# Transformer-style blocks with attention, recurrent mixing and a routed eight-expert MoE

A Trainium2 kernel in Tile, and a series of changes to it. Each change is traced through the code, then its result is given.

Dense layers split each weight tile and each activation into a high and a low F32R part, and TensorE sums the products in PSUM, whose banks carry the tags `mm`, `sm` and `at`. In the expert stage `Ahead` streams weight chunks through `nc.sync.dma_start` into a ring of `act`, `tmp` and `raw` tiles, and `load_w` splits all but the `WHOLE` chunks of 64-slot experts into `hi` and `lo` slots. `experts` walks 8 experts of 7 blocks; each step runs `gate_up` for the current block, interleaved with `features` and `down` of the previous one, which accumulates in the two `at` banks `dn` until `combine` adds them to `R.xt`. Experts 2, 4 and 6 have 64 slots and use `BlockFew`, which places high parts in columns 0:64 and low parts in columns 64:128 of one stationary operand. Tile dependencies and slot releases order the engines, and a conditional second `experts` call takes tokens beyond the slots.

## The inputs

The reference program's inputs, by name, type and shape:

~~~text
x: float32 [1, 256, 1024]
p: float32 [1, 1, 256, 256]
g_pre: float32 [1, 1024]
w_in: float32 [1, 1024, 6272]
rel_bias: float32 [32, 8]
mu_shift: float32 [1, 2176]
w0: float32 [1, 512]
w_up: float32 [1, 64, 512]
a0: float32 [1, 512]
a_up: float32 [1, 64, 512]
k_k: float32 [1, 512]
k_a: float32 [1, 512]
r_k: float32 [1, 8, 64]
ln_x_w: float32 [1, 512]
ln_x_b: float32 [1, 512]
p_a: float32 [1, 512, 1024]
p_b: float32 [1, 512, 1024]
w_out: float32 [1, 1024, 1024]
g_post: float32 [1, 1024]
w_ple_up: float32 [1, 256, 1024]
w_ple_gate: float32 [1, 1024, 1024]
positions_2: int32 [1, 256]
mix_norm_2: float32 [2, 1024]
w_in_2: float32 [2, 1024, 2752]
q_a_norm_2: float32 [2, 384]
w_q_b_2: float32 [2, 384, 768]
kv_a_norm_2: float32 [2, 256]
w_kv_b_2: float32 [2, 256, 1024]
hg_lower_bounds_2: float32 [2, 512]
hg_out_norm_2: float32 [2, 128]
w_out_2: float32 [2, 1024, 1024]
ffn_norm_2: float32 [2, 1024]
dense_w_gate_2: float32 [1, 1024, 2816]
dense_w_up_2: float32 [1, 1024, 2816]
dense_w_down_2: float32 [1, 2816, 1024]
moe_router_2: float32 [1, 1024, 8]
moe_w_gate_2: float32 [1, 8, 1024, 3584]
moe_w_up_2: float32 [1, 8, 1024, 3584]
moe_w_down_2: float32 [1, 8, 3584, 1024]
final_norm_2: float32 [1024]
~~~

## The kernel

This version passes the check below. Parts that the changes do not touch are left out, as marked.

~~~python
import functools
import math
from contextlib import ExitStack
import numpy as np
import concourse.bass as bass
import concourse.tile as tile
from concourse import mybir
from concourse._compat import with_exitstack
RANK = [0, 1, 5, 2, 6, 3, 7, 4]
FEW = 5
SLOTS = [128 if r < FEW else 64 for r in RANK]
def shape_constants():
    f = np.float32
    i = np.arange(128)
    out = {}
    ident = np.eye(128, dtype=f)
    blk64 = (i[:, None] // 64 == i[None, :] // 64).astype(f)
    swap = ident[:, (i // 64) * 64 + (i % 64 + 32) % 64]
    anti = ident[::-1].copy()
    s, t = np.meshgrid(np.arange(64), np.arange(64), indexing="ij")
    ll = np.tile(np.concatenate([(s <= t).astype(f), (s < t).astype(f)], 1), (2, 1))
    tm, tmt = [], []
    for m in (1, 2, 4, 8, 16, 32):
        blk = (s // (2 * m) == t // (2 * m)) & (s // m % 2 == 0) & (t // m % 2 == 1)
        tmt.append(np.tile(blk.astype(f), (2, 1)))
        tm.append(np.tile(blk.T.astype(f), (2, 1)))
    eye64 = np.tile(np.eye(64, dtype=f), (2, 1))
    out["c1"] = np.concatenate([ident, blk64, anti, ll, eye64] + tm + tmt, 1)
    S, T = np.meshgrid(i, i, indexing="ij")
    level = lambda m: (S // (2 * m) == T // (2 * m)) & (S // m % 2 == 0) & (T // m % 2 == 1)
    hg = [level(m).astype(f) for m in (1, 2, 4, 8, 16)]
    causal = np.where(T <= S, f(0), f(-1e30))
    inv = (10000.0 ** (-np.arange(0, 64, 2) / 64.0)).astype(f)
    rope = np.stack([np.tile(inv, 4), np.where(i % 64 < 32, f(-1), f(1))], 1).astype(f)
    out["c2"] = np.concatenate([swap, causal] + hg + [rope], 1)
    order = np.concatenate([i, i % 64, 7 - np.arange(8) + 1e5 * (np.arange(8) == 0), np.arange(8), RANK, SLOTS])
    out["c3"] = np.concatenate([(S < T).astype(f), np.tile(order.astype(f), (128, 1))], 1)
# ... lines 38 to 49 left out
def columns(inputs, names):
    return np.ascontiguousarray(np.concatenate([np.asarray(inputs[n]).reshape(-1, 128) for n in names], 0).T)
# ... lines 52 to 60 left out
def column_of(shapes, names):
    at, n = {}, 0
    for s in names:
        at[s] = n
        n += int(np.prod(shapes[s])) // 128
    return at, n
F32 = mybir.dt.float32
F32R = mybir.dt.float32r
I32 = mybir.dt.int32
AF = mybir.ActivationFunctionType
ALU = mybir.AluOpType
AX = mybir.AxisListType
PSUM = bass.MemoryType.PSUM
P, T = 128, 256
WT = 1024
AHEAD = 1000
HL = 6
PARTED = 4
NA = 25
NR = 4
NB = 6
NH = 7
EPS, EPSGN = 1e-6, 64e-5
class Builder:
    def __init__(self, ctx, tc, a):
        self.ctx, self.tc, self.nc, self.a = ctx, tc, tc.nc, a
        pool = lambda name, bufs, **k: ctx.enter_context(tc.tile_pool(name=name, bufs=bufs, **k))
        self.cp = pool("const", 1)
        self.wr = pool("weights", NR)
        self.ap = pool("acts", NA)
        self.sp = pool("small", 2)
        self.ps = pool("psum", 3, space=PSUM)
        self.dr = pool("scratch", 1, space=bass.MemoryType.DRAM)
        self.queue = []
        self.uid = 0
    def name(self, s):
        self.uid += 1
        return f"{s}_{self.uid}"
    def act(self, s="a", dt=F32, n=WT):
        return self.ap.tile([P, n], dt, tag="a", name=self.name(s))
    def act4(self, s="a", dt=F32):
        return self.act(s, dt).rearrange("p (k t) -> p k t", t=T)
    def tmp(self, s="b", dt=F32):
        return self.ap.tile([P, 1024], dt, tag="b", name=self.name(s), bufs=NB)
    def tmp4(self, s="b", dt=F32):
        return self.tmp(s, dt).rearrange("p (k t) -> p k t", t=T)
    def raw(self, s="raw", dt=F32):
        return self.wr.tile([P, WT], dt, tag="raw", name=self.name(s))
    def half(self, s="h", n=64, dt=F32):
        t = self.ap.tile([P, 512], dt, tag="h", name=self.name(s), bufs=NH)
        return t.rearrange("p (i t) -> p i t", t=n)
    def small(self, n, s="s", bufs=None, dt=F32):
        return self.sp.tile([P, n], dt, tag=f"{s}{n}", name=self.name(s), bufs=bufs)
    def mm(self):
        return self.ps.tile([P, 512], F32, tag="mm", name=self.name("mm"))
    def sm(self):
        return self.ps.tile([P, 512], F32, tag="sm", name=self.name("sm"))
    def at(self):
        return self.ps.tile([P, 512], F32, tag="at", name=self.name("at"), bufs=2)
    def later(self, *gens, ahead=0):
        line = list(gens)
        self.queue.append((line, ahead))
        return line
    def after(self, line, gen, ahead=0):
        if line:
            line.append(gen)
            return line
        return self.later(gen, ahead=ahead)
    def fill(self, n=1):
        for _ in range(n):
            for entry in list(self.queue):
                line, ahead = entry
                while line:
                    try:
                        if ahead:
                            with self.tc.high_priority(offset=ahead):
                                next(line[0])
                        else:
                            next(line[0])
                        break
                    except StopIteration:
                        line.pop(0)
                if not line:
                    self.queue.remove(entry)
    def drain(self):
        while self.queue:
            self.fill()
    def run(self, gen, per=1):
        for _ in gen:
            self.fill(per)
    def load_w(self, src, kc, n, spread=None, raw=None, ready=False):
        nc = self.nc
        if raw is None:
            raw = self.raw()
        hi = self.wr.tile([P, WT], F32R, tag="hi", name=self.name("hi"), bufs=HL)
        lo = self.wr.tile([P, WT], F32R, tag="lo", name=self.name("lo"), bufs=HL)
# ... lines 157 to 165 left out
        return spread(r3, hi, lo)
    def wsrc(self, w, r0, kc, c0, n):
        return w[r0:r0 + P * kc, c0:c0 + n].rearrange("(k p) n -> p k n", p=P)
    def pass3(self, out, wh, wl, xh, xl, first, last):
        mm = self.nc.tensor.matmul
        mm(out, wh, xh, start=first, stop=False)
        mm(out, wh, xl, start=False, stop=False)
        mm(out, wl, xh, start=False, stop=last)
    def span(self, x, kcs, w, c0, nts, bank, k0, kk, load=None, first=None, last=None):
        xh, xl = x
        gw = nts * P
# ... lines 177 to 185 left out
    def banks(self, nts):
        return [self.mm().rearrange("p (a t) -> p a t", t=T) for _ in range((nts + 1) // 2)]
    def dense(self, x, kcs, w, c0, n, evac, step=256, load=None):
        steps, g0 = [], 0
        while g0 < n:
            steps.append((g0, min(step if isinstance(step, int) else step[min(len(steps), len(step) - 1)], n - g0)))
            g0 += steps[-1][1]
        for g0, gn in steps:
            nts = gn // P
            banks = self.banks(nts)
            kstep = min(kcs, WT // (nts * P))
            for k0 in range(0, kcs, kstep):
                self.span(x, kcs, w, c0 + g0, nts, banks, k0, min(kstep, kcs - k0), load)
                if k0 + kstep < kcs:
                    yield
            for b, bank in enumerate(banks):
                nn = min(2, nts - 2 * b)
                evac(g0 // P + 2 * b, nn, bank[:, :nn, :])
            yield
    def dense_late(self, x, kcs, w, n, evac, wait=3, order=(0, 1)):
        half = kcs // 2
        groups = []
        def part(g, banks, i):
            self.span(x, kcs, w, g * T, 2, banks, order[i] * half, half, first=i == 0, last=i == 1)
        def end(g, banks):
            part(g, banks, 1)
            evac(2 * g, 2, banks[0])
        for g in range(n // T):
            if len(groups) == wait:
                end(*groups.pop(0))
                yield
# ... lines 217 to 240 left out
    def setup(self):
# ... lines 242 to 244 left out
        v1, v2 = cp.tile([P, n1], F32, name="vec1"), cp.tile([P, n2], F32, name="vec2")
# ... lines 246 to 249 left out
        self.ones = cp.tile([P, P], F32, name="ones")
        nc.vector.memset(self.ones, 1.0)
        warm(self, self.ones[0:1, 0:1], AF.Sigmoid)
        self.ident = cp.tile([P, P], F32, name="ident")
        nc.scalar.dma_start(self.ident, a["c1"][:, :P])
        nc.scalar.dma_start(v2, a["vec2"])
        self.eps6 = cp.tile([P, 1], F32, name="eps6")
        nc.vector.memset(self.eps6, EPS)
        self.epsgn = cp.tile([P, 1], F32, name="epsgn")
# ... lines 259 to 263 left out
    def rstds(self, groups, s):
        n = Norm(self, [g[1] for g in groups], s)
        for i, (parts, _) in enumerate(groups):
            for p in parts:
                for k in range(0, p.shape[1], 2):
                    n.add(p[:, k:min(k + 2, p.shape[1]), :], i)
        return n.finish()
    def spread(self, inv, heads, width, bank=None):
        nc = self.nc
        per = P // width
# ... lines 274 to 283 left out
        return out
    def head_inv(self, sq, heads, width, scale, bias, newton=True, floor=None):
        nc = self.nc
        per = P // width
# ... lines 288 to 301 left out
        return inv
    def rsqrt(self, out, x, scale, bias, newton):
        nc = self.nc
        if newton:
            nc.vector.tensor_scalar(out, x, scale, bias, op0=ALU.mult, op1=ALU.add)
            self.newton(out)
        else:
            nc.scalar.activation(out, x, AF.Sqrt, bias={EPS: self.eps6, EPSGN: self.epsgn}[bias], scale=scale)
            nc.vector.reciprocal(out, out)
    def newton(self, x):
        V = self.nc.vector
# ... lines 313 to 316 left out
        for i in range(3):
            V.tensor_mul(t, y, y)
            V.scalar_tensor_tensor(t, t, -0.5, x, op0=ALU.mult, op1=ALU.mult)
            V.scalar_tensor_tensor(x if i == 2 else y, t, 1.5, y, op0=ALU.add, op1=ALU.mult)
    def split(self, parts, gain=None, s="x"):
        nc = self.nc
        hs, ls = [], []
        k0 = 0
        for p in parts:
            k = p.shape[1]
            h, l = self.act4(s + "h", F32R), self.act4(s + "l", F32R)
            if gain is None:
                for j in range(0, k, 2):
                    js = slice(j, min(k, j + 2))
                    nc.scalar.copy(h[:, js, :], p[:, js, :])
                    nc.vector.tensor_sub(l[:, js, :], p[:, js, :], h[:, js, :].bitcast(F32))
            else:
                for j in range(k):
                    g = gain(k0 + j)
                    nc.scalar.activation(h[:, j, :], p[:, j, :], AF.Copy, scale=g)
                    nc.vector.scalar_tensor_tensor(l[:, j, :], p[:, j, :], g, h[:, j, :].bitcast(F32),
                                                   op0=ALU.mult, op1=ALU.subtract)
            k0 += k
            hs.append(h)
            ls.append(l)
        return (lambda k: hs[k // 4][:, k % 4, :]), (lambda k: ls[k // 4][:, k % 4, :])
    @staticmethod
    def bc(r, n):
        return r[:, None, :].to_broadcast([P, n, r.shape[-1]])
# ... lines 346 to 354 left out
def busy(B, l, r, n):
    ps = B.at()
    for _ in range(n):
        B.nc.tensor.matmul(ps[:, :r.shape[-1]], l, r, start=True, stop=True)
def warm(B, x, func):
    w = B.small(2, "warm")
    B.nc.scalar.activation(w[0:1, 0:1], x, AF.Square)
    B.nc.scalar.activation(w[0:1, 1:2], w[0:1, 0:1], func)
class Norm:
    def __init__(self, B, nfeat, s="rstd"):
        self.B, self.nfeat, self.s, self.acc = B, nfeat, s, [None] * len(nfeat)
    def add(self, x, i=0):
        B, nc = self.B, self.B.nc
        k = x.shape[1]
        sq = B.half("sq", T)[:, :k, :]
        nc.scalar.activation(sq, x, AF.Square)
        if self.acc[i] is None:
            self.acc[i] = sq
        else:
            acc = self.acc[i][:, :k, :]
            nc.vector.tensor_add(acc, acc, sq)
# ... lines 376 to 389 left out
class Normed:
    def __init__(self, B, X, gain):
        self.B, self.X, self.gain = B, X, gain
        self.h, self.l = [], []
        self.norm = Norm(B, [1024])
        self.x = (lambda k: self.h[k // 4][:, k % 4, :]), (lambda k: self.l[k // 4][:, k % 4, :])
    def pair(self, k0):
        return self.X[k0 // 4][:, k0 % 4:k0 % 4 + 2, :]
    def split(self, k0):
        B, nc = self.B, self.B.nc
        if k0 % 4 == 0:
            self.h.append(B.act4("uh", F32R))
            self.l.append(B.act4("ul", F32R))
        x = self.pair(k0)
        for j in range(2):
            g, h, l = self.gain(k0 + j), self.x[0](k0 + j), self.x[1](k0 + j)
            nc.scalar.activation(h, x[:, j, :], AF.Copy, scale=g)
            nc.vector.scalar_tensor_tensor(l, x[:, j, :], g, h.bitcast(F32), op0=ALU.mult, op1=ALU.subtract)
    def stat(self, k0):
        self.norm.add(self.pair(k0))
    def chunk(self, k0):
        self.split(k0)
        self.stat(k0)
    def finish(self):
        self.rt, self.r = self.norm.finish()[0]
def silu2(B, x):
    for k in range(0, x.shape[1], 2):
        t, y = B.half("silu", T), x[:, k:k + 2, :]
        B.nc.scalar.activation(t, y, AF.Tanh, scale=0.5)
        B.nc.vector.scalar_tensor_tensor(y, t, 1.0, y, op0=ALU.add, op1=ALU.mult)
AT1 = 300
KAPPA = math.exp(-0.5)
def residual_in(B):
    X = [B.act4("X"), B.act4("X")]
    def loads():
        for k in range(0, 8, 2):
            B.nc.sync.dma_start(X[k // 4][:, k % 4:k % 4 + 2, :], B.a["x_f"][:, k:k + 2, :])
            yield
    return X, loads()
# ... lines 429 to 439 left out
def bias_strips(B):
    nc, a = B.nc, B.a
    rel = B.sp.tile([33, 8], F32, tag="rel", name="rel", bufs=1)
# ... lines 443 to 450 left out
    d = B.dr.tile([8, 384], F32, name="strips")
# ... lines 452 to 454 left out
def attention(B, q, k, va, y):
    nc = B.nc
    for h in range(8):
# ... lines 458 to 463 left out
        yield from softmax_pv(B, [(q[hs, h // 2, :], k[hs, h // 2, :])], (B.anti, hank[:, h % 2, :]),
                              [va[:, j, h * 64:(h + 1) * 64] for j in range(2)], hs, y[hs, h // 2, :], None)
def softmax_pv(B, qk, bias, vs, rows, out, causal, scale=1.0, bank=None):
    nc = B.nc
    bank = bank or B.at
# ... lines 469 to 508 left out
def rwkv(B, R, K, V, wd, Y):
    nc, v = B.nc, B.v1
    mm = nc.tensor.matmul
    H = (slice(0, 64), slice(64, 128))
# ... lines 513 to 601 left out
def rwkv_core(B, ar, bk, V, e1, Y):
    nc = B.nc
    mm = nc.tensor.matmul
    H = (slice(0, 64), slice(64, 128))
# ... lines 606 to 609 left out
    LM = lambda i, h: lmb[i // 4][:, h * 512 + (i % 4) * P:h * 512 + (i % 4 + 1) * P]
# ... lines 611 to 642 left out
    def each(fn):
        ps = i8(B.sm())
        for i in range(8):
            for h in range(2):
                fn(ps[rows(h), i, :], i, h)
        return ps
    b3 = lambda m, n=8: m[:, None, :].to_broadcast([m.shape[0], n, 64])
    Tm, Tt = B.half("T"), B.half("Tt")
    AT = lambda i, h: LM(i, h)[rows(h), 64:128]
# ... lines 652 to 680 left out
    PC = e1.rearrange("p h (c t) -> p (h c) t", t=64)[:, :, 63:64]
# ... lines 682 to 687 left out
    S = {1: iv(N0, 0)}
# ... lines 689 to 698 left out
    def y_of(o, i, h):
        hp, c = divmod(i, 4)
        mm(o, tav[h][:, i, :], LM(i, h)[:, 0:64], start=True, stop=c == 0)
        if c:
            mm(o, S[c][rows(h), hp, :], RW[rows(h), i, :], start=False, stop=True)
    nc.scalar.copy(Y.rearrange("p h (c t) -> p (h c) t", t=64), each(y_of))
    yield
def block1(B, start):
# ... lines 707 to 709 left out
    N = Normed(B, X, lambda k: v("g_pre", k))
# ... lines 711 to 726 left out
    def plain(dst):
        return lambda nt, n, ps: nc.vector.tensor_mul(dst[:, nt:nt + n, :], ps, B.bc(N.r, n))
# ... lines 729 to 748 left out
    def scaled_q(nt, n, ps):
        nc.vector.scalar_tensor_tensor(q[:, nt:nt + n, :], ps, 0.125, B.bc(N.r, n), op0=ALU.mult, op1=ALU.mult)
# ... lines 751 to 758 left out
    def gate_ya():
        silu2(B, za)
        nc.vector.tensor_mul(ya, ya, za)
        yield
# ... lines 763 to 774 left out
    def first(nt, n, ps):
        o = ga[nt // 4][:, nt % 4:nt % 4 + n, :]
        nc.vector.scalar_tensor_tensor(o, o, 1.0, ps, op0=ALU.add, op1=ALU.mult)
    def second(nt, n, ps):
        o = gb[nt // 4][:, nt % 4:nt % 4 + n, :]
        nc.vector.scalar_tensor_tensor(o, o, 1.0, ps, op0=ALU.add, op1=ALU.mult)
        oa = ga[nt // 4][:, nt % 4:nt % 4 + n, :]
        nc.vector.tensor_add(oa, oa, o)
# ... lines 783 to 822 left out
PER = 2
HAHEAD = 0
def start2(B):
# ... lines 826 to 830 left out
    lb = cp.tile([P, 8], F32, name="lb")
# ... lines 832 to 949 left out
def hgrn_out(B, l, A0, A1, iv, out):
# ... lines 951 to 968 left out
    yield
def mixer(B, l, X, N, done, ahead=lambda: None):
    nc, a, v = B.nc, B.a, B.v2
    mm = nc.tensor.matmul
# ... lines 973 to 976 left out
    def plain(dst):
        return lambda nt, n, ps: nc.vector.tensor_mul(dst[:, nt:nt + n, :], ps, B.bc(rstd, n))
# ... lines 979 to 987 left out
    def load_kv(k0, kk):
        def spread(r3, hi_, lo_):
            m = kk * 384
            h3, l3 = (t[:, :m].rearrange("p (k n) -> p k n", k=kk) for t in (hi_, lo_))
            for d, n, s in ((0, 320, 0), (320, 64, 256)):
                nc.scalar.copy(h3[:, :, d:d + n], r3[:, :, s:s + n])
                nc.vector.tensor_sub(l3[:, :, d:d + n], r3[:, :, s:s + n], h3[:, :, d:d + n].bitcast(F32))
            return h3, l3
        return B.load_w(B.wsrc(w, k0 * P, kk, 384, 320), kk, 320, spread)
# ... lines 997 to 1004 left out
        def spread(r3, hi_, lo_):
            r4 = r3[:, 0, :].rearrange("p (h n) -> p h n", n=192)
            for s0, s1, d0 in ((0, 128, 0), (128, 192, 512)):
                h3, l3 = (t[:, d0:d0 + 4 * (s1 - s0)].rearrange("p (h n) -> p h n", h=4) for t in (hi_, lo_))
                nc.scalar.copy(h3, r4[:, :, s0:s1])
                nc.vector.tensor_sub(l3, r4[:, :, s0:s1], h3.bitcast(F32))
            return hi_[:, None, :768], lo_[:, None, :768]
        return B.load_w(B.wsrc(a["w_q_b_2"][l], k0 * P, 1, 0, 768), 1, 768, spread)
    def qout(nt, n, ps):
        dst = qn[:, nt:nt + n, :] if nt < 4 else qpe
        nc.vector.tensor_mul(dst, ps, B.bc(rq, n))
        if nt == 4:
            with B.tc.high_priority(offset=AHEAD):
                rope(B, qpe)
# ... lines 1019 to 1041 left out
    for i in range(2):
        nc.scalar.activation(vt[:, i, :], outs[i], AF.Copy, scale=rkt[:, i:i + 1])
    B.fill(PER)
    B.run(B.dense(cqs, 3, None, 0, 768, qout, step=768, load=load_q), PER)
    ao = B.act4("ao")
    def head(h):
        hs = slice(64 * (h % 2), 64 * (h % 2) + 64)
        return softmax_pv(B, [(qn[:, h, :], kn[:, h, :]), (qpe[hs, h // 2, :], kpe[hs, :])], None,
                          [vt[:, j, h * P:(h + 1) * P] for j in range(2)], slice(0, P), ao[:, h, :], B.causal,
                          192 ** -0.5, (B.at, B.sm)[h // 2])
    def heads():
        yield from together(*(head(h) for h in range(4)))
        if l:
            warm(B, ao[0:1, 3, 0:1], AF.Sqrt)
    B.later(heads(), ahead=AHEAD)
    oh, ol = B.act4("oh", F32R), B.act4("ol", F32R)
    def gate(nt, n, ps):
        while line:
            B.fill()
        s = slice(nt, nt + n)
        plain(hg)(nt, n, ps)
        silu2(B, hg[:, s])
        nc.vector.tensor_mul(ro[:, s], ro[:, s], hg[:, s])
        nc.scalar.copy(oh[:, s], ro[:, s])
        nc.vector.tensor_sub(ol[:, s], ro[:, s], oh[:, s].bitcast(F32))
    B.run(B.dense(xs, 8, w, 2240, 512, gate), PER)
    ahead()
    B.drain()
    rh, rl = (lambda k: oh[:, k, :]), (lambda k: ol[:, k, :])
    ah, al = B.split([ao], s="o")
    ahead()
    os_ = (lambda k: ah(k) if k < 4 else rh(k - 4)), (lambda k: al(k) if k < 4 else rl(k - 4))
    B.run(B.dense_late(os_, 8, a["w_out_2"][l], 1024, residual(B, X, done), order=(1, 0)))
def residual(B, X, done=None):
    def f(nt, n, ps):
        x = X[nt // 4][:, nt % 4:nt % 4 + n, :]
        B.nc.vector.tensor_add(x, ps, x)
        if done:
            done(nt)
    return f
def ffn(B, X, N, done):
# ... lines 1083 to 1086 left out
    FF = 2816
    hh = [B.act4("hh", F32R) for _ in range(6)]
    hl = [B.act4("hl", F32R) for _ in range(6)]
    for g0 in range(0, FF, 256):
        G = B.half("G", T)
        def gate(nt, n, ps, G=G):
            nc.vector.tensor_mul(G, ps, B.bc(r, n))
            nc.scalar.activation(G, G, AF.Silu)
        def up(nt, n, ps, G=G, g=g0 // 256):
            t = B.half("t", T)
            nc.vector.tensor_mul(t, ps, B.bc(r, n))
            nc.vector.tensor_mul(t, t, G)
            s = slice(2 * (g % 2), 2 * (g % 2) + 2)
            nc.scalar.copy(hh[g // 2][:, s, :], t)
            nc.vector.tensor_sub(hl[g // 2][:, s, :], t, hh[g // 2][:, s, :].bitcast(F32))
        B.run(B.dense(xs, 8, a["dense_w_gate_2"][0], g0, 256, gate))
        B.run(B.dense(xs, 8, a["dense_w_up_2"][0], g0, 256, up))
    warm(B, hh[5][0:1, 1, 0:1].bitcast(F32), AF.Sqrt)
    hid = (lambda k: hh[k // 4][:, k % 4, :]), (lambda k: hl[k // 4][:, k % 4, :])
    B.run(B.dense(hid, 22, a["dense_w_down_2"][0], 0, 1024, residual(B, X, done)))
E, FF, CAP = 8, 3584, 128
BUSY = 8
PRE = 8,6,2,4,4,4
BLOCKS = 7
WHOLE = 1,
DOWNS = (), (), (0,), (1, 2, 3)
def expert_loads(B, who):
    a = B.a
    gate_up, down = a["moe_gu"], a["moe_w_down_2"][0]
    of = lambda w, e: w[e] if who[e] is None else w[bass.ds(who[e], 1)][0]
    def downs(i, k):
        e, g = divmod(i, BLOCKS)
        yield i + 1, e, ("d", g, k), B.wsrc(of(down, e), g * 512 + k * P, 1, 0, 1024), 1, 1024
    last = E * BLOCKS - 1
    for i in range(last + 1):
        e, g = divmod(i, BLOCKS)
        for k in range(4):
            for j, key in enumerate("gu"):
                yield i, e, (key, g, 2 * k), of(gate_up, e)[g, k, j].rearrange("p (k n) -> p k n", k=2), 2, 512
            for kd in DOWNS[k] if i else ():
                yield from downs(i - 1, kd)
    for n in range(2):
        for k in (0, 2):
            yield last + 1, e, ("d", g, n, k), B.wsrc(of(down, e), g * 512 + k * P, 2, n * 512, 512), 2, 512
class Ahead:
    def __init__(self, B, ring=(), slots=None):
        self.B, self.slots = B, slots
        self.who = [None] * E
        self.loads = expert_loads(B, self.who)
        self.keys, self.tiles, self.ring, self.parted, self.his = [], {}, list(ring), set(), []
    def fetch(self, n=1, place=None, load=None):
        for _ in range(n):
            i, e, key, src, kc, w = load or next(self.loads)
            at = place or self.ring.pop(0)
            while i >= BLOCKS and not place and at != self.B.act:
                at = self.ring.pop(0)
            self.ring.append(at)
            raw = at("ring")[:, :WT]
            view = raw.rearrange("p (k n) -> p k n", k=kc)
            self.B.nc.sync.dma_start(view, src)
            if self.slots and self.slots[e] < P and key[0] == "d" and key[2] in WHOLE:
                self.tiles[e, key] = lambda view=view: view
                continue
            self.keys.append((e, key))
            self.tiles[e, key] = functools.partial(self.B.load_w, src, kc, w, raw=raw, ready=True)
    def split(self, n=1):
        for _ in range(n):
            key = self.keys.pop(0)
            parts = self.tiles[key]()
            self.tiles[key] = lambda parts=parts: parts
            self.parted.add(key)
            self.his.append(parts[0])
    def get(self, key):
        while key not in self.tiles:
            self.fetch()
        while key in self.keys:
            self.split()
        self.parted.discard(key)
        while len(self.parted) < PARTED:
            if self.keys:
                self.split()
                continue
            load = next(self.loads, None)
            if load is None:
                break
            self.fetch(load=load)
        return self.tiles.pop(key)()
class Router:
    def __init__(self, B, X):
        nc, a = B.nc, B.a
        self.B, self.X = B, X
        c3, c3r = B.half("c3", 512)[:, 0, :416], B.half("c3r", 256, F32R)[:, 0, :]
        nc.sync.dma_start(c3, a["c3"])
        self.iota, self.iota2 = c3[:, 128:256], c3[:, 256:384]
        self.tie, self.eid, self.ranks, self.slots = (c3[:, 384 + 8 * i:392 + 8 * i] for i in range(4))
        self.before, self.each = (c3r[:, s:s + P] for s in (0, 128))
        nc.vector.tensor_copy(self.before, c3[:, 0:128])
        nc.vector.tensor_copy(self.each, B.ones)
        rw = B.small(64, "rw", bufs=1)
        nc.sync.dma_start(rw.rearrange("p (k e) -> p k e", e=E), a["moe_router_2"][0].rearrange("(k p) e -> p k e", p=P))
        r3 = rw.rearrange("p (k e) -> p k e", e=E)
        nc.vector.tensor_mul(r3, r3, B.v2("ffn_norm_2", 8, 8)[:, :, None].to_broadcast([P, 8, E]))
        self.rw = rw
        self.xt = self.ht = self.acc = None
        self.ss = B.small(8, "ss", bufs=1).rearrange("p (t k) -> p t k", t=2)
    def chunk(self, k0):
        B, nc = self.B, self.B.nc
# ... lines 1194 to 1198 left out
        for i in range(2):
            k = k0 + i
            for tt in range(2):
                ts = slice(tt * P, tt * P + P)
                mm(self.acc[:, tt * E:(tt + 1) * E], x[:, i, ts], self.rw[:, k * E:(k + 1) * E],
                   start=k == 0 and tt == 0, stop=k == 7 and tt == 1)
        pt = B.sm().rearrange("p (t i n) -> p t i n", t=2, i=2)
        for tt in range(2):
            for i in range(2):
                nc.tensor.transpose(pt[:, tt, i, :], x[:, i, tt * P:tt * P + P], B.ident)
        for tt in range(2):
            x = pt[:, tt].rearrange("p i n -> p (i n)")
            h, l = (y[:, k0 * P:(k0 + 2) * P] for y in self.ht[tt])
            nc.scalar.copy(h, x)
            nc.vector.tensor_sub(l, x, h.bitcast(F32))
        for tt in range(2):
# ... lines 1215 to 1217 left out
    def finish(self):
# ... lines 1219 to 1222 left out
        W = B.small(192, "route", bufs=1)
        self.gates, self.gates0 = (B.small(32, s, bufs=1).rearrange("p (t e g) -> p t e g", t=2, g=2)
                                   for s in ("gates", "gates0"))
        t3 = lambda i: W[:, 16 * i:16 * i + 16].rearrange("p (t e) -> p t e", e=E)
        L, idx, key, oh1, oh2, L2, g1, pos, p1 = (t3(i) for i in range(9))
        s2 = lambda i: W[:, 144 + 2 * i:146 + 2 * i]
        m1, m2, i1, z, za, zb = (s2(i) for i in range(6))
# ... lines 1230 to 1234 left out
        def first(l, m, oh):
            V.tensor_reduce(m, l, axis=AX.X, op=ALU.max)
            V.tensor_tensor(key, l, b8(m), op=ALU.is_equal)
            V.tensor_mul(key, idx, key)
            V.tensor_reduce(i1, key, axis=AX.X, op=ALU.min)
            V.tensor_tensor(oh, idx, b8(i1), op=ALU.is_equal)
        first(L, m1, oh1)
        V.scalar_tensor_tensor(L2, oh1, -3e38, L, op0=ALU.mult, op1=ALU.add)
        first(L2, m2, oh2)
        mr = B.small(16, "mask", bufs=1, dt=F32R)
        mask = mr.rearrange("p (t e) -> p t e", e=E)
        V.tensor_add(mask, oh1, oh2)
# ... lines 1247 to 1254 left out
        O = B.small(208, "order", bufs=1)
# ... lines 1256 to 1266 left out
        def turns(out, x):
            for t in range(2):
                V.tensor_mul(prod[:, t], sel, rows(x[:, t]))
            V.tensor_reduce(out, prod, axis=AX.X, op=ALU.add)
# ... lines 1271 to 1277 left out
        def gating():
# ... lines 1279 to 1299 left out
            V.tensor_scalar(over, over, 0.0, None, op0=ALU.max)
            self.most = B.small(1, "cnt", bufs=1, dt=I32)
            V.tensor_reduce(self.most, over, axis=AX.X, op=ALU.max)
        self.gating = gating
    def residual(self):
        B = self.B
        self.xt = [B.act("xt") for _ in range(2)]
        for x, (h, l) in zip(self.xt, self.ht):
            B.nc.vector.tensor_add(x, h.bitcast(F32), l.bitcast(F32))
def dispatch(B, R, pair, pos, gates, slots, out):
    nc = B.nc
    mm = nc.tensor.matmul
    D = B.half("D", 512, F32R)[:, 0, :].rearrange("p (t s) -> p t s", t=2)
# ... lines 1313 to 1316 left out
    if R.gating:
        R.gating()
        R.gating = None
    place = lambda: (B.tmp, B.raw)[pair % 2]("xh", F32R)
    xh = [[place().rearrange("p (k s) -> p k s", s=T) for _ in range(2)] for _ in range(2)]
    out["xh"] = xh
    for k2 in range(4):
        ps = (B.at if pair == 0 and k2 > 1 else B.sm)().rearrange("p (k s) -> p k s", s=T)
        for i in range(2):
            k = k2 * 2 + i
# ... lines 1327 to 1330 left out
        for i in range(2):
            k = k2 * 2 + i
            g = B.v2("ffn_norm_2", 8 + k)
            h, l = (xh[half][k // 4][:, k % 4, :] for half in range(2))
            nc.scalar.activation(h, ps[:, i, :], AF.Copy, scale=g)
            few = [slots[2 * pair + j] < P for j in range(2)]
            if not any(few):
                nc.vector.scalar_tensor_tensor(l, ps[:, i, :], g, h.bitcast(F32), op0=ALU.mult, op1=ALU.subtract)
                continue
            for j in range(2):
                s = slice(j * P + 64 * few[j], (j + 1) * P)
# ... lines 1342 to 1346 left out
    for j in range(2):
        for tt in range(2):
            mm(pg[:, 2 * j:2 * j + 2], D[:, tt, j * P:(j + 1) * P].bitcast(F32), gates[:, tt, 2 * pair + j, :],
               start=tt == 0 and j == 0, stop=tt == 1 and j == 1)
    sg = B.small(4, "sg", bufs=3)
    nc.vector.tensor_copy(sg, pg[:, 0:4])
    out["sg"] = sg
    yield
    pt = B.sm()
    for j in range(2):
        for tt in range(2):
            nc.tensor.transpose(pt[:, j * T + tt * P:j * T + (tt + 1) * P], D[:, tt, j * P:(j + 1) * P].bitcast(F32), B.ident)
    DT = B.half("DT", 512, F32R)[:, 0, :].rearrange("p (e t) -> p e t", e=2)
    nc.vector.tensor_copy(DT, pt.rearrange("p (e t) -> p e t", e=2))
    out["DT"] = DT
    yield
class Block:
    def __init__(self, B, e, g, S, ahead):
        self.B, self.e, self.g = B, e, g
        self.j, self.ahead = e % 2, ahead
        self.xh, self.inv = S["xh"], S["sg"][:, 2 * self.j + 1:2 * self.j + 2]
        self.get = lambda *key: ahead.get((e, key))
        self.G, self.U = B.mm(), B.mm()
    def x(self, half, k):
        return self.xh[half][k // 4][:, k % 4, self.j * P:(self.j + 1) * P]
    def gate_up(self, k0):
        mm = self.B.nc.tensor.matmul
        G, U = self.G, self.U
        gh, gl = self.get("g", self.g, k0)
        uh, ul = self.get("u", self.g, k0)
        for k in range(2):
            f, l = k0 + k == 0, k0 + k == 7
            x0, x1 = self.x(0, k0 + k), self.x(1, k0 + k)
            mm(G, x0, gh[:, k, :], start=f, stop=False)
            mm(G, x0, gl[:, k, :], start=False, stop=False)
            mm(U, x0, uh[:, k, :], start=f, stop=False)
            mm(U, x0, ul[:, k, :], start=False, stop=False)
            mm(G, x1, gh[:, k, :], start=False, stop=l)
            mm(U, x1, uh[:, k, :], start=False, stop=l)
    def evict(self):
        nc, s = self.B.nc, self.B.half("hs", 512)[:, 0, :]
        nc.scalar.activation(s, self.G, AF.Silu, scale=self.inv)
        nc.vector.scalar_tensor_tensor(s, self.U, self.inv, s, op0=ALU.mult, op1=ALU.mult)
        self.s = s
    def features(self):
        B, nc = self.B, self.B.nc
        pt = B.sm()
        for i in range(4):
            nc.tensor.transpose(pt[:, i * P:(i + 1) * P], self.s[:, i * P:(i + 1) * P], B.ident)
        self.hh, self.hl = B.half("hh", P, F32R), B.half("hl", P, F32R)
        p4 = pt.rearrange("p (k s) -> p k s", s=P)
        nc.scalar.copy(self.hh, p4)
        nc.vector.tensor_sub(self.hl, p4, self.hh.bitcast(F32))
    def down(self, dn, k):
        mm = self.B.nc.tensor.matmul
        wh, wl = self.get("d", self.g, k)
        f, l = self.g == 0 and k == 0, self.g == BLOCKS - 1 and k == 3
        for n in range(2):
            c = slice(n * 512, n * 512 + 512)
            mm(dn[n], self.hh[:, k, :], wh[:, 0, c], start=f, stop=False)
            mm(dn[n], self.hh[:, k, :], wl[:, 0, c], start=False, stop=False)
            mm(dn[n], self.hl[:, k, :], wh[:, 0, c], start=False, stop=l)
    def down_last(self, dn):
        mm = self.B.nc.tensor.matmul
        for n in range(2):
            for k0 in (0, 2):
                wh, wl = self.get("d", self.g, n, k0)
                for i in range(2):
                    mm(dn[n], self.hh[:, k0 + i, :], wh[:, i, :], start=False, stop=False)
                    mm(dn[n], self.hl[:, k0 + i, :], wh[:, i, :], start=False, stop=False)
                    mm(dn[n], self.hh[:, k0 + i, :], wl[:, i, :], start=False, stop=k0 + i == 3)
class BlockFew(Block):
    def gate_up(self, k0):
        mm = self.B.nc.tensor.matmul
        G, U = self.G, self.U
        gh, gl = self.get("g", self.g, k0)
        uh, ul = self.get("u", self.g, k0)
        for k in range(2):
            f, l = k0 + k == 0, k0 + k == 7
            x = self.x(0, k0 + k)
            mm(G, x, gh[:, k, :], start=f, stop=False)
            mm(G, x, gl[:, k, :], start=False, stop=l)
            mm(U, x, uh[:, k, :], start=f, stop=False)
            mm(U, x, ul[:, k, :], start=False, stop=l)
    def evict(self):
        nc = self.B.nc
        hi, inv = self.ahead.his[-2], self.B.small(1, "inv", bufs=2)
        nc.scalar.activation(inv, hi[:, 0, 0:1].bitcast(F32), AF.Identity, scale=0.0, bias=self.inv)
        self.s = [self.B.half(s, 512)[:, 0, :] for s in ("hs", "hu")]
        for s, ps in zip(self.s, (self.G, self.U)):
            nc.scalar.activation(s, ps, AF.Copy, scale=inv)
    def features(self):
        B, nc = self.B, self.B.nc
        f = B.half("hf", 512)[:, 0, :].rearrange("p (a k s) -> p a k s", a=2, s=64)
        for a, x in enumerate(self.s):
            pt = B.sm()
            for i in range(4):
                nc.tensor.transpose(pt[:, i * P:(i + 1) * P], x[:, i * P:(i + 1) * P], B.ident)
            nc.vector.tensor_reduce(f[:, a], pt.rearrange("p (k c s) -> p k s c", c=2, s=64), axis=AX.X, op=ALU.add)
        nc.scalar.activation(f[:, 0], f[:, 0], AF.Silu)
        nc.vector.tensor_mul(f[:, 0], f[:, 0], f[:, 1])
        self.f = f[:, 0]
        self.hh = B.half("hh", P, F32R)
        nc.scalar.copy(self.hh[:, :, 0:64], self.f)
        nc.vector.tensor_sub(self.hh[:, :, 64:128], self.f, self.hh[:, :, 0:64].bitcast(F32))
    def down(self, dn, k):
        mm = self.B.nc.tensor.matmul
        w = self.get("d", self.g, k)
        f, l = self.g == 0 and k == 0, self.g == BLOCKS - 1 and k == 3
        for n in range(2):
            c = slice(n * 512, n * 512 + 512)
            if k in WHOLE:
                mm(dn[n][0:64, :], self.f[:, k, :], w[:, 0, c], start=False, stop=False)
            else:
                mm(dn[n], self.hh[:, k, :], w[0][:, 0, c], start=f, stop=False)
                mm(dn[n], self.hh[:, k, :], w[1][:, 0, c], start=False, stop=l)
def combine(B, R, j, S, dn, last=None):
    nc = B.nc
    mm = nc.tensor.matmul
    DT, sg = S["DT"], S["sg"][:, 2 * j:2 * j + 1]
    yh, yl = B.tmp("yh", F32R), B.tmp("yl", F32R)
    for n in range(2):
        s = slice(n * 512, n * 512 + 512)
        nc.scalar.activation(yh[:, s], dn[n], AF.Copy, scale=sg)
        nc.vector.scalar_tensor_tensor(yl[:, s], dn[n], sg, yh[:, s].bitcast(F32), op0=ALU.mult, op1=ALU.subtract)
    yield
    for n in range(2):
        for tt in range(2):
            s = slice(n * 512, n * 512 + 512)
            ps = B.sm()
            mm(ps, DT[:, j, tt * P:(tt + 1) * P], yh[:, s], start=True, stop=False)
            mm(ps, DT[:, j, tt * P:(tt + 1) * P], yl[:, s], start=False, stop=True)
            nc.vector.tensor_add(R.xt[tt][:, s], R.xt[tt][:, s], ps)
            if last is not None:
                last.part(tt, n)
    yield
class Finish:
    def __init__(self, B, xt, gain):
        self.B, self.xt, self.gain = B, xt, gain
        self.o = [B.act("o") for _ in range(2)]
        self.ss = B.small(4, "fss", bufs=1)
    def part(self, tt, n):
        B, nc = self.B, self.B.nc
# ... lines 1490 to 1493 left out
        if n == 0:
            return
        nc.vector.tensor_mul(o[:, :512], self.xt[tt][:, :512], self.gain[:, :512])
        nc.vector.tensor_add(ss[:, 0:1], ss[:, 0:1], ss[:, 1:2])
        nc.scalar.activation(ss[:, 0:1], ss[:, 0:1], AF.Sqrt, bias=B.eps6, scale=1.0 / 1024)
        nc.vector.reciprocal(ss[:, 0:1], ss[:, 0:1])
        nc.scalar.activation(o[:, :512], o[:, :512], AF.Copy, scale=ss[:, 0:1])
        nc.vector.scalar_tensor_tensor(o[:, s], self.xt[tt][:, s], ss[:, 0:1], self.gain[:, s], op0=ALU.mult, op1=ALU.mult)
        (nc.scalar if tt else nc.sync).dma_start(B.a["out"][0, tt * P:(tt + 1) * P, :], o)
def experts(B, R, pos, gates, slots, gain, ahead):
    S, nxt = {}, None
    coming = dispatch(B, R, 0, pos, gates, slots, S)
    for _ in range(5):
        next(coming)
    prev = left = None
    for i in range(E * BLOCKS):
        e, g = divmod(i, BLOCKS)
        if g == 0 and e and e % 2 == 0:
            S = nxt
        if g == 0 and e % 2 and e + 1 < E:
            nxt = {}
            coming = dispatch(B, R, e // 2 + 1, pos, gates, slots, nxt)
        b = (Block if slots[e] == P else BlockFew)(B, e, g, S, ahead)
        for k in range(4):
            b.gate_up(2 * k)
            if k == 0 and prev is not None:
                prev.features()
            if k == 1 and g == 1:
                if left is not None:
                    for _ in left:
                        pass
                dn = [B.at() for _ in range(2)]
            if k == 3:
                b.evict()
            if prev is not None:
                if k == 2 and prev.g == 0:
                    prev.dn = dn
                for kd in DOWNS[k]:
                    prev.down(prev.dn, kd)
        if e == 0 and g == 4 and R.xt is None:
            R.residual()
        if coming is not None and (e or g):
            next(coming, None)
        if prev is not None and prev.g == BLOCKS - 1:
            left = combine(B, R, prev.j, prev.S, dn)
            next(left)
        b.S, b.dn = S, None if g == 0 else dn
        prev = b
    warm(B, prev.s[0:1, 0:1], AF.Sqrt)
    prev.features()
    prev.down_last(dn)
    for _ in combine(B, R, prev.j, S, dn, Finish(B, R.xt, gain())):
        pass
def moe(B, R, ahead):
    nc, a = B.nc, B.a
    R.finish()
    def gain():
        g, f = B.raw("gfin"), a["final_norm_2"]
        nc.sync.dma_start(g, bass.AP(tensor=f.tensor, offset=f.offset, ap=[[0, P], [1, 1024]]))
        return g
    for q in range(1, E):
        ahead.who[q] = nc.values_load(R.who[0:1, q:q + 1], engines=(mybir.EngineType.SP,), min_val=0, max_val=E - 1,
                                      skip_runtime_bounds_check_because="the sum of a one-hot row times 0 .. 7")
    experts(B, R, R.pos, R.gates, SLOTS, gain, ahead)
    most = nc.values_load(R.most[0:1, 0:1], min_val=0, max_val=256)
    with B.tc.If(most > 0):
        pos2 = B.small(16, "pos2", bufs=1).rearrange("p (t e) -> p t e", e=E)
        nc.vector.tensor_sub(pos2, R.pos0, R.cap[:, None, :].to_broadcast([P, 2, E]))
        experts(B, R, pos2, R.gates0, [P] * E, gain, Ahead(B, [B.act] * 10))
def program(B):
# ... lines 1564 to 1569 left out
    pre = Ahead(B, slots=SLOTS)
    steps = iter((lambda: pre.fetch(PRE[0], B.act), lambda: (pre.fetch(PRE[1], B.act), pre.fetch(PRE[2], B.tmp))))
    R = Router(B, X)
    mixer(B, 1, X, n1, R.chunk, lambda: next(steps)())
    pre.fetch(PRE[3], B.raw)
    pre.split(PRE[4])
    pre.fetch(PRE[4])
    pre.fetch(PRE[5], B.act)
    moe(B, R, pre)
@with_exitstack
def kernel_body(ctx: ExitStack, tc: tile.TileContext, a):
    B = Builder(ctx, tc, a)
    program(B)
_OUTS = [((1, 256, 1024), "float32")]
def kernel(**inputs):
# ... lines 1585 to 1592 left out
    for name, x in host.items():
        x = _np.ascontiguousarray(x)
        arrays[f"in_{name}_dram"] = x
        a[name] = nc.dram_tensor(f"in_{name}_dram", x.shape, _mybir.dt.from_np(x.dtype), kind="ExternalInput").ap()
    shape, dtype = _OUTS[0]
    a["out"] = nc.dram_tensor("out_0_dram", shape, _mybir.dt.from_np(_np.dtype(dtype)), kind="ExternalOutput").ap()
# ... lines 1599 to 1603 left out
~~~

## The check

Each version is built for the chip and then run in the instruction-level simulator with its race detector on. The run must end, and the outputs must be finite and agree with the reference within bounds. A version can fail by a data race (a PSUM bank conflict among them), a semaphore race, a deadlock, NaN or inf, wrong values, a read of memory that it has not written, or a refusal by the build. The simulator fills memory that was never written with NaN and refuses most reads of bytes that still belong to an earlier tile. Tile gives a tile its slot at its first write; tiles of one tag take their slots in the order in which the code first writes them, while other ready work may be reordered; a deadlock over slots is found when the kernel is built.

## Change 1, to the kernel above

~~~diff
--- before.py
+++ after.py
@@ -1154,22 +1154,11 @@
             key = self.keys.pop(0)
             parts = self.tiles[key]()
             self.tiles[key] = lambda parts=parts: parts
-            self.parted.add(key)
-            self.his.append(parts[0])
     def get(self, key):
         while key not in self.tiles:
             self.fetch()
         while key in self.keys:
             self.split()
-        self.parted.discard(key)
-        while len(self.parted) < PARTED:
-            if self.keys:
-                self.split()
-                continue
-            load = next(self.loads, None)
-            if load is None:
-                break
-            self.fetch(load=load)
         return self.tiles.pop(key)()
 class Router:
     def __init__(self, B, X):
@@ -1363,7 +1352,7 @@
 class Block:
     def __init__(self, B, e, g, S, ahead):
         self.B, self.e, self.g = B, e, g
-        self.j, self.ahead = e % 2, ahead
+        self.j = e % 2
         self.xh, self.inv = S["xh"], S["sg"][:, 2 * self.j + 1:2 * self.j + 2]
         self.get = lambda *key: ahead.get((e, key))
         self.G, self.U = B.mm(), B.mm()
@@ -1430,11 +1419,9 @@
             mm(U, x, ul[:, k, :], start=False, stop=l)
     def evict(self):
         nc = self.B.nc
-        hi, inv = self.ahead.his[-2], self.B.small(1, "inv", bufs=2)
-        nc.scalar.activation(inv, hi[:, 0, 0:1].bitcast(F32), AF.Identity, scale=0.0, bias=self.inv)
         self.s = [self.B.half(s, 512)[:, 0, :] for s in ("hs", "hu")]
         for s, ps in zip(self.s, (self.G, self.U)):
-            nc.scalar.activation(s, ps, AF.Copy, scale=inv)
+            nc.scalar.activation(s, ps, AF.Copy, scale=self.inv)
     def features(self):
         B, nc = self.B, self.B.nc
         f = B.half("hf", 512)[:, 0, :].rearrange("p (a k s) -> p a k s", a=2, s=64)
~~~

The change removes the read-ahead loop and the `parted` and `his` bookkeeping from `Ahead`, and lets `BlockFew.evict` scale by `self.inv` directly instead of through a copied `inv` tile. Two things are to be checked: whether the `sg` tile behind `self.inv` still holds the current pair's values at every `evict`, and whether on-demand `fetch` and `split` calls in `get` obtain ring, `hi` and `lo` slots without deadlock.

`sg = B.small(4, "sg", bufs=3)` is written once per `dispatch`, and `experts` runs four of them: pair 0 before the loop, pairs 1, 2 and 3 from block 0 of experts 1, 3 and 5. In the first call only the fourth needs an old slot, pair 0's. The last reader of that slot is the first part of `combine` for expert 1, run by `next(left)` at `i` = 14, while pair 3 starts at `i` = 35. `BlockFew` serves experts 2, 4 and 6 and is built with their own `S`. The removed activation computed 0.0 times `hi` plus `self.inv`, so the scale is the same number.

`expert_loads` yields its `g`, `u` and `d` keys in the order in which `gate_up` and `down` ask for them. After the untouched `PRE` prefetch, `get` therefore fetches and splits only the key it returns. `pre.split(PRE[4])` fills 4 of the 6 `hi` and `lo` slots; later, one `gate_up` holds two pairs and one `down` holds one. A new ring tile or pair waits only for instructions that stand earlier in the code, so no circle can close.

Verdict: it passes the check.

Result: the version passed the check.

## Change 2, to the kernel above

~~~diff
--- before.py
+++ after.py
@@ -1421,13 +1421,11 @@
         G, U = self.G, self.U
         gh, gl = self.get("g", self.g, k0)
         uh, ul = self.get("u", self.g, k0)
-        for k in range(2):
-            f, l = k0 + k == 0, k0 + k == 7
-            x = self.x(0, k0 + k)
-            mm(G, x, gh[:, k, :], start=f, stop=False)
-            mm(G, x, gl[:, k, :], start=False, stop=l)
-            mm(U, x, uh[:, k, :], start=f, stop=False)
-            mm(U, x, ul[:, k, :], start=False, stop=l)
+        for ps, h, lo in ((G, gh, gl), (U, uh, ul)):
+            for k in range(2):
+                x = self.x(0, k0 + k)
+                mm(ps, x, h[:, k, :], start=k0 + k == 0, stop=False)
+                mm(ps, x, lo[:, k, :], start=False, stop=k0 + k == 7)
     def evict(self):
         nc = self.B.nc
         hi, inv = self.ahead.his[-2], self.B.small(1, "inv", bufs=2)
~~~

The change reorders the matmuls of `BlockFew.gate_up` so that all those into `G` for both values of `k` come before all those into `U`. Two things are to be checked: whether the `start` and `stop` flags still open and close each accumulation in `G` and `U` exactly once, and whether `gh`, `gl`, `uh` and `ul` keep their `hi` and `lo` slots until their last matmul.

`G` and `U` are two `B.mm()` tiles of [P, 512] fp32, 2 KiB per partition each, one bank apiece, so a start in `U` clears nothing in `G`. A block calls `gate_up` with `k0` = 0, 2, 4 and 6, and each call puts four matmuls into each bank: 16 per bank. `start=k0 + k == 0` is true once, on the first `h`; `stop=k0 + k == 7` is true once, on the last `lo`. Within a bank the sequence stays `h`, `lo` for `k` = 0 and then for `k` = 1, so even the order of the sums is kept.

Both `get` calls stand before the loops. Each discards its key from `parted` and refills that set to `PARTED = 4`, so the gate pair, the up pair and four read-ahead pairs are live: 6, which is `HL`. The next split is traced in a later `get`, behind all eight matmuls of this call. Issuing `U` after `G` lets the gate pair be released earlier; no tile needed by these matmuls waits for a slot that they hold.

Verdict: it passes the check.

Result: the version passed the check.

## Change 3, on top of change 1

~~~diff
--- before.py
+++ after.py
@@ -74,9 +74,8 @@
 P, T = 128, 256
 WT = 1024
 AHEAD = 1000
-HL = 6
-PARTED = 4
-NA = 25
+HL = 4
+NA = 29
 NR = 4
 NB = 6
 NH = 7
@@ -1106,9 +1105,9 @@
     B.run(B.dense(hid, 22, a["dense_w_down_2"][0], 0, 1024, residual(B, X, done)))
 E, FF, CAP = 8, 3584, 128
 BUSY = 8
-PRE = 8,6,2,4,4,4
+PRE = 10, 8, 2, 4, 4, 6
 BLOCKS = 7
-WHOLE = 1,
+WHOLE = 0, 2
 DOWNS = (), (), (0,), (1, 2, 3)
 def expert_loads(B, who):
     a = B.a
@@ -1133,10 +1132,10 @@
         self.B, self.slots = B, slots
         self.who = [None] * E
         self.loads = expert_loads(B, self.who)
-        self.keys, self.tiles, self.ring, self.parted, self.his = [], {}, list(ring), set(), []
-    def fetch(self, n=1, place=None, load=None):
+        self.keys, self.tiles, self.ring = [], {}, list(ring)
+    def fetch(self, n=1, place=None):
         for _ in range(n):
-            i, e, key, src, kc, w = load or next(self.loads)
+            i, e, key, src, kc, w = next(self.loads)
             at = place or self.ring.pop(0)
             while i >= BLOCKS and not place and at != self.B.act:
                 at = self.ring.pop(0)
@@ -1433,20 +1432,21 @@
         nc.scalar.activation(f[:, 0], f[:, 0], AF.Silu)
         nc.vector.tensor_mul(f[:, 0], f[:, 0], f[:, 1])
         self.f = f[:, 0]
-        self.hh = B.half("hh", P, F32R)
-        nc.scalar.copy(self.hh[:, :, 0:64], self.f)
-        nc.vector.tensor_sub(self.hh[:, :, 64:128], self.f, self.hh[:, :, 0:64].bitcast(F32))
+        self.hh = B.half("hh", P, F32R)[:, :2, :]
+        odd = self.f[:, 1:4:2, :]
+        nc.scalar.copy(self.hh[:, :, 0:64], odd)
+        nc.vector.tensor_sub(self.hh[:, :, 64:128], odd, self.hh[:, :, 0:64].bitcast(F32))
     def down(self, dn, k):
         mm = self.B.nc.tensor.matmul
         w = self.get("d", self.g, k)
-        f, l = self.g == 0 and k == 0, self.g == BLOCKS - 1 and k == 3
+        f, l = self.g == 0 and k == 1, self.g == BLOCKS - 1 and k == 3
         for n in range(2):
             c = slice(n * 512, n * 512 + 512)
             if k in WHOLE:
                 mm(dn[n][0:64, :], self.f[:, k, :], w[:, 0, c], start=False, stop=False)
             else:
-                mm(dn[n], self.hh[:, k, :], w[0][:, 0, c], start=f, stop=False)
-                mm(dn[n], self.hh[:, k, :], w[1][:, 0, c], start=False, stop=l)
+                mm(dn[n], self.hh[:, k // 2, :], w[0][:, 0, c], start=f, stop=False)
+                mm(dn[n], self.hh[:, k // 2, :], w[1][:, 0, c], start=False, stop=l)
 def combine(B, R, j, S, dn, last=None):
     nc = B.nc
     mm = nc.tensor.matmul
@@ -1493,6 +1493,9 @@
     for _ in range(5):
         next(coming)
     prev = left = None
+    def down(k):
+        if prev is not None:
+            prev.down(prev.dn, k)
     for i in range(E * BLOCKS):
         e, g = divmod(i, BLOCKS)
         if g == 0 and e and e % 2 == 0:
~~~

The change resizes `HL`, `NA` and `PRE`, makes chunks 0 and 2 `WHOLE`, keeps only chunks 1 and 3 in `hh`, moves the start flag to `k == 1`, and adds an uncalled helper. Two things are to be checked: whether the prefetched tiles fit the slots of their tags without deadlock, and whether the `start=f` matmul precedes every other write to `dn` for its expert.

`PRE` places 10 and 8 tiles in `act`, 2 in `tmp` and 4 in `raw`; `pre.split(PRE[4])` returns four `act` slots, `pre.fetch(PRE[4])` refills them, and six more make 24 of `NA = 29`. The four split pairs fill `HL = 4`, and the fifth split is traced after `gate_up(0)`, whose matmuls free the first. The prefetch fits.

Expert 2 is the first with 64 slots. Its `dn` is two fresh `B.at()` tiles taken at `g == 1`, `k == 1`. At `k == 2`, `DOWNS` calls `prev.down(prev.dn, 0)`; chunks 1, 2 and 3 follow at `k == 3`. With `WHOLE = 0, 2`, chunk 0 goes to `mm(dn[n][0:64, :], self.f[:, k, :], w[:, 0, c], start=False, stop=False)`, so the bank's first matmul carries no start. The Trainium skill's page "PSUM — Partial Sum Buffer" says such a matmul adds where written-bits are set, and earlier matmuls in that bank leave them set. The addition reads bytes still owned by an earlier tile, which the simulator refuses. A second fault comes later: the start at chunk 1 overwrites chunk 0's product, which a chip would lose.

Verdict: it reads memory that it has not written, or goes out of bounds.

Result: the version read memory that it had not written, or went out of bounds.

~~~text
RuntimeError: Attempt to read data for psum tensor at_2007_11993 (id: 372) accessed memory that's potentially conflicting with
  - at_1697_10819 (line 118, id: 340)
~~~

## Change 4, on top of change 1

~~~diff
--- before.py
+++ after.py
@@ -74,9 +74,8 @@
 P, T = 128, 256
 WT = 1024
 AHEAD = 1000
-HL = 6
-PARTED = 4
-NA = 25
+HL = 4
+NA = 29
 NR = 4
 NB = 6
 NH = 7
@@ -1106,9 +1105,9 @@
     B.run(B.dense(hid, 22, a["dense_w_down_2"][0], 0, 1024, residual(B, X, done)))
 E, FF, CAP = 8, 3584, 128
 BUSY = 8
-PRE = 8,6,2,4,4,4
+PRE = 10, 8, 2, 4, 4, 6
 BLOCKS = 7
-WHOLE = 1,
+WHOLE = 1, 2
 DOWNS = (), (), (0,), (1, 2, 3)
 def expert_loads(B, who):
     a = B.a
@@ -1133,10 +1132,10 @@
         self.B, self.slots = B, slots
         self.who = [None] * E
         self.loads = expert_loads(B, self.who)
-        self.keys, self.tiles, self.ring, self.parted, self.his = [], {}, list(ring), set(), []
-    def fetch(self, n=1, place=None, load=None):
+        self.keys, self.tiles, self.ring = [], {}, list(ring)
+    def fetch(self, n=1, place=None):
         for _ in range(n):
-            i, e, key, src, kc, w = load or next(self.loads)
+            i, e, key, src, kc, w = next(self.loads)
             at = place or self.ring.pop(0)
             while i >= BLOCKS and not place and at != self.B.act:
                 at = self.ring.pop(0)
@@ -1433,9 +1432,10 @@
         nc.scalar.activation(f[:, 0], f[:, 0], AF.Silu)
         nc.vector.tensor_mul(f[:, 0], f[:, 0], f[:, 1])
         self.f = f[:, 0]
-        self.hh = B.half("hh", P, F32R)
-        nc.scalar.copy(self.hh[:, :, 0:64], self.f)
-        nc.vector.tensor_sub(self.hh[:, :, 64:128], self.f, self.hh[:, :, 0:64].bitcast(F32))
+        self.hh = B.half("hh", P, F32R)[:, :2, :]
+        split = self.f[:, 0:4:3, :]
+        nc.scalar.copy(self.hh[:, :, 0:64], split)
+        nc.vector.tensor_sub(self.hh[:, :, 64:128], split, self.hh[:, :, 0:64].bitcast(F32))
     def down(self, dn, k):
         mm = self.B.nc.tensor.matmul
         w = self.get("d", self.g, k)
@@ -1445,8 +1445,8 @@
             if k in WHOLE:
                 mm(dn[n][0:64, :], self.f[:, k, :], w[:, 0, c], start=False, stop=False)
             else:
-                mm(dn[n], self.hh[:, k, :], w[0][:, 0, c], start=f, stop=False)
-                mm(dn[n], self.hh[:, k, :], w[1][:, 0, c], start=False, stop=l)
+                mm(dn[n], self.hh[:, k // 3, :], w[0][:, 0, c], start=f, stop=False)
+                mm(dn[n], self.hh[:, k // 3, :], w[1][:, 0, c], start=False, stop=l)
 def combine(B, R, j, S, dn, last=None):
     nc = B.nc
     mm = nc.tensor.matmul
~~~

The change resizes `HL`, `NA` and `PRE`, makes chunks 1 and 2 `WHOLE`, and keeps only chunks 0 and 3 of `self.f` in a two-chunk `hh` indexed by `k // 3`. Two things are to be checked: whether each `hh[:, k // 3, :]` holds the chunk that matches `w` for that `k`, and whether the larger prefetch and smaller `HL` leave every tile a slot without deadlock.

`downs` gives key `k` the 128 weight rows from `g * 512 + k * P`, which belong to chunk `k` of `self.f`. `self.f[:, 0:4:3, :]` holds chunks 0 and 3, and both halves of `hh` are made from it. `WHOLE = 1, 2` leaves `k` = 0 and 3 to the split branch: 0 // 3 = 0 and 3 // 3 = 1. Chunks 1 and 2 use `self.f` and the unsplit `view`, after `k` = 0 of block 0 has opened all 128 rows of `dn[n]`.

Four more 4 KiB `act` tiles cost 16 KiB per partition; two fewer `hi` and two fewer `lo` return it. At the two `ahead()` calls the ring holds 10 and 18 `act` tiles instead of 8 and 14, covered by four more slots. After the mixer, `split` returns four, `fetch` reuses them and six more make 24; adding the four row tiles in `ht` gives at most 28 of 29. `split(4)` fills `HL = 4`, and the fifth split is traced in `gate_up(4)`, behind the matmuls of `gate_up(0)`. On-demand `get` then keeps two pairs live, so waits point backwards only.

Verdict: it passes the check.

Result: the version passed the check.

## Change 5, on top of change 4

~~~diff
--- before.py
+++ after.py
@@ -1439,7 +1439,7 @@
     def down(self, dn, k):
         mm = self.B.nc.tensor.matmul
         w = self.get("d", self.g, k)
-        f, l = self.g == 0 and k == 0, self.g == BLOCKS - 1 and k == 3
+        f, l = self.g == 0 and k == 1, self.g == BLOCKS - 1 and k == 3
         for n in range(2):
             c = slice(n * 512, n * 512 + 512)
             if k in WHOLE:
~~~

The change moves the condition for `f` in `BlockFew.down` from `k == 0` to `k == 1` in block `g == 0`. Two things are to be checked: whether `stop=l` still falls on the last matmul into `dn` for the expert, and whether the first matmul into each `dn[n]` for an expert overwrites what the bank held rather than adding to it.

`DOWNS` runs chunk 0 at `k == 2` and chunks 1, 2, 3 at `k == 3`, so the last matmuls of block 6 are those of chunk 3. Chunk 3 is outside `WHOLE = 1, 2`, and its `w[1]` matmul carries `stop=l` for both `n`. The stop keeps its place.

`f` is now true only for `k` = 1 of block 0. That chunk takes the `WHOLE` branch, whose matmul is written with `start=False`; in the split branch `k` is 0 or 3 and `f` is always false. `BlockFew` therefore never issues a start into `dn`. Experts 0 and 1 use `Block.down`, so expert 2 meets this first: at `i` = 15 `dn` becomes two new `B.at()` tiles, and chunk 0 of block 0 writes all 128 rows without a start. Written-bits are changed by TensorE alone, as the Trainium skill's page "PSUM — Partial Sum Buffer" states, so bits from the bank's earlier use remain set. The matmul into the `at` tile adds, and so reads bytes that still belong to an earlier tile; the simulator refuses it. A chip would add the leftovers into the expert's output.

Verdict: it reads memory that it has not written, or goes out of bounds.

Result: the version read memory that it had not written, or went out of bounds.

~~~text
RuntimeError: Attempt to read data for psum tensor at_2007_11993 (id: 372) accessed memory that's potentially conflicting with
  - sm_2003_11977 (line 116, id: 368)
~~~

## Change 6, on top of change 2

~~~diff
--- before.py
+++ after.py
@@ -1456,8 +1456,8 @@
             if k in WHOLE:
                 mm(dn[n][0:64, :], self.f[:, k, :], w[:, 0, c], start=False, stop=False)
             else:
-                mm(dn[n], self.hh[:, k, :], w[0][:, 0, c], start=f, stop=False)
-                mm(dn[n], self.hh[:, k, :], w[1][:, 0, c], start=False, stop=l)
+                mm(dn[n], self.hh[:, k // 3, :], w[0][:, 0, c], start=f, stop=False)
+                mm(dn[n], self.hh[:, k // 3, :], w[1][:, 0, c], start=False, stop=l)
 def combine(B, R, j, S, dn, last=None):
     nc = B.nc
     mm = nc.tensor.matmul
~~~

The change makes `BlockFew.down` index `hh` by `k // 3` instead of `k` in its split branch, while `features` and `WHOLE` stay as they are. Two things are to be checked: whether `hh[:, k // 3, :]` is the feature chunk that matches `w` for every `k` outside `WHOLE`, and whether the `WHOLE` branch supplies each chunk that the split branch does not.

`features` fills `hh` with all four chunks: `nc.scalar.copy(self.hh[:, :, 0:64], self.f)` puts chunk `c` at `hh[:, c, :]`, and the `tensor_sub` puts its low part beside it. `down` receives for key `k` the weight rows from `g * 512 + k * P`, which belong to chunk `k`. With `WHOLE = 1,` the split branch runs for `k` = 0, 2 and 3. The new index gives 0 // 3 = 0, 2 // 3 = 0 and 3 // 3 = 1. Chunk 0 is right, but the weight rows of chunk 2 meet the features of chunk 0, and those of chunk 3 meet the features of chunk 1.

The `WHOLE` branch runs only for `k` = 1 and supplies `self.f[:, 1, :]`. Chunks 2 and 3 of `self.f` thus enter no matmul at all. The indices 0 and 1 lie inside `hh`, the start at `k` = 0 and the stop at `k` = 3 are untouched, so nothing stops the program. Half of the 512 features in each of 7 blocks of experts 2, 4 and 6 are paired with foreign weights, and `combine` adds those sums into `R.xt`: wrong values.

Verdict: it gives wrong values.

Result: the version gave wrong values.

~~~text
output 0 (1, 256, 1024): relative error 3.753e-01 (under 2e-2 is asked for); farthest at (0, 77, 96): -1.5759098529815674 for 1.678228735923767
~~~

## Change 7, on top of change 4

~~~diff
--- before.py
+++ after.py
@@ -1445,8 +1445,8 @@
             if k in WHOLE:
                 mm(dn[n][0:64, :], self.f[:, k, :], w[:, 0, c], start=False, stop=False)
             else:
-                mm(dn[n], self.hh[:, k // 3, :], w[0][:, 0, c], start=f, stop=False)
-                mm(dn[n], self.hh[:, k // 3, :], w[1][:, 0, c], start=False, stop=l)
+                mm(dn[n], self.hh[:, k // 2, :], w[0][:, 0, c], start=f, stop=False)
+                mm(dn[n], self.hh[:, k // 2, :], w[1][:, 0, c], start=False, stop=l)
 def combine(B, R, j, S, dn, last=None):
     nc = B.nc
     mm = nc.tensor.matmul
~~~

The change makes the split branch of `BlockFew.down` index the two-chunk `hh` by `k // 2` instead of `k // 3`. Two things are to be checked: whether `hh[:, k // 2, :]` is the chunk that `features` stored from `self.f[:, 0:4:3, :]` for each `k` outside `WHOLE`, and whether chunks 1 and 2 reach `dn` only through `self.f` in the `WHOLE` branch.

`split = self.f[:, 0:4:3, :]` takes chunks 0 and 3, so `hh[:, 0, :]` holds chunk 0 and `hh[:, 1, :]` holds chunk 3, each with its high part in columns 0:64 and its low part in 64:128. `WHOLE = 1, 2` leaves exactly `k` = 0 and `k` = 3 for the split branch. There 0 // 2 = 0 and 3 // 2 = 1, so the rows of `w` from `g * 512` meet chunk 0, and those from `g * 512 + 384` meet chunk 3. The quotients for `k` = 1 and 2 would be 0 and 1, but neither value reaches these lines.

For `k` = 1 and 2 the first branch multiplies `self.f[:, k, :]` by the unsplit `view` that `fetch` stored, into `dn[n][0:64, :]`, and does not touch `hh`. Those matmuls have `start=False` and follow `k` = 0, whose `start=f` in block 0 opened all 128 rows of the bank. Each of the four chunks is therefore added once, against its own weight rows, and `stop=l` stays on `k` = 3, the last one.

Verdict: it passes the check.

Result: the version passed the check.

## Change 8, on top of change 4

~~~diff
--- before.py
+++ after.py
@@ -1433,9 +1433,9 @@
         nc.vector.tensor_mul(f[:, 0], f[:, 0], f[:, 1])
         self.f = f[:, 0]
         self.hh = B.half("hh", P, F32R)[:, :2, :]
-        split = self.f[:, 0:4:3, :]
-        nc.scalar.copy(self.hh[:, :, 0:64], split)
-        nc.vector.tensor_sub(self.hh[:, :, 64:128], split, self.hh[:, :, 0:64].bitcast(F32))
+        odd = self.f[:, 1:4:2, :]
+        nc.scalar.copy(self.hh[:, :, 0:64], odd)
+        nc.vector.tensor_sub(self.hh[:, :, 64:128], odd, self.hh[:, :, 0:64].bitcast(F32))
     def down(self, dn, k):
         mm = self.B.nc.tensor.matmul
         w = self.get("d", self.g, k)
~~~

The change makes `BlockFew.features` fill the two chunks of `hh` from `self.f[:, 1:4:2, :]` instead of `self.f[:, 0:4:3, :]`, leaving `down` and `WHOLE` alone. Two things are to be checked: whether the high and low parts in `hh` come from the same chunk of `self.f`, and whether `hh[:, k // 3, :]` in `down` holds the chunk that matches `w` for each `k` outside `WHOLE`.

`odd = self.f[:, 1:4:2, :]` takes chunks 1 and 3. `nc.scalar.copy(self.hh[:, :, 0:64], odd)` stores the high parts, and the `tensor_sub` subtracts those same high parts from `odd`, so each low part belongs to its own chunk. The split itself is consistent: `hh[:, 0, :]` is chunk 1 and `hh[:, 1, :]` is chunk 3.

`down` still uses `WHOLE = 1, 2` and the index `k // 3`, so its split branch runs for `k` = 0 and 3. For `k` = 3 it reads `hh[:, 1, :]`, chunk 3, which matches `w`. For `k` = 0 it reads `hh[:, 0, :]`, chunk 1, while `w` holds the rows from `g * 512`, which belong to chunk 0. Chunk 1 also enters through `self.f[:, k, :]` with its own weights, so it is used twice, and chunk 0 is used nowhere. Start and stop flags and shapes are unchanged, so nothing halts. A quarter of the features in each of 7 blocks of experts 2, 4 and 6 is replaced by another quarter, and `combine` carries the wrong sums into `R.xt` and the output.

Verdict: it gives wrong values.

Result: the version gave wrong values.

~~~text
output 0 (1, 256, 1024): relative error 2.646e-01 (under 2e-2 is asked for); farthest at (0, 139, 139): -0.7326547503471375 for 1.460060954093933
~~~
